# A change to a kernel

A Trainium2 kernel in raw Bass. Each change is traced through the code before it is run; then its result is given, and at the end why.

## The inputs

From the reference program:

~~~python
D_MODEL = 1024
BATCH = 1
SEQ = 128
DEPTH = 2
DEC_BATCH = 1
DEC_SEQ = 256
PAST_LEN = 128
GRID_W = 64
N_EVEN = (DEPTH + 1) // 2
N_ODD = DEPTH // 2
RMS_EPS = 1e-6
NEG_INF = -1e30
SSD_INNER = D_MODEL
SSD_HEADDIM = 64
SSD_HEADS = SSD_INNER // SSD_HEADDIM
SSD_GROUPS = 2
SSD_STATE = 128
SSD_CONV = 5
SSD_CHUNK = 128
SSD_XBC = SSD_INNER + 2 * SSD_GROUPS * SSD_STATE
HY_CH = D_MODEL
HY_ORDER = 2
HY_SHORT = 3
HY_BANDS = 16
HY_FEAT = 1 + 2 * HY_BANDS
HY_HID = 64
HY_MIN_DECAY = abs(math.log(1e-2) / 1.5)
HY_MAX_DECAY = abs(math.log(1e-2) / 0.3)
EVEN_IN = SSD_INNER + SSD_XBC + SSD_HEADS + 3 * HY_CH
EVEN_OUT = SSD_INNER + HY_CH
HEAD_DIM = 64
NA_HEADS = D_MODEL // 128
NA_WIDTH = NA_HEADS * HEAD_DIM
NA_WIN_R = 8
NA_WIN_C = 16
NA_QCB = 16
NA_KCB = NA_QCB + NA_WIN_C
MLA_HEADS = D_MODEL // 128
MLA_Q_RANK = D_MODEL // 4
MLA_KV_RANK = D_MODEL // 8
MLA_NOPE = 64
MLA_ROPE = 32
MLA_V = 64
MLA_QK = MLA_NOPE + MLA_ROPE
ROPE_FREQS = MLA_ROPE // 4
MOE_GROUPS = 4
~~~

The reference program's inputs, by name, type and shape:

~~~text
x_prompt: float32 [1, 128, 1024]
x_sample: float32 [1, 256, 1024]
state_ssd: float32 [1, 1, 2, 16, 64, 128]
cache_na_k: float32 [1, 1, 8, 128, 64]
cache_na_v: float32 [1, 1, 8, 128, 64]
cache_mla_ckv: float32 [1, 1, 128, 128]
cache_mla_krope: float32 [1, 1, 128, 32]
c: float32 [1, 1024]
c_ctx: float32 [1024]
w_ada: float32 [2, 1024, 6144]
b_ada: float32 [2, 6144]
norm_mix: float32 [2, 1024]
norm_ffn: float32 [2, 1024]
norm_final: float32 [1024]
ev_w_in: float32 [1, 1024, 5648]
ev_conv_w: float32 [1, 5, 1536]
ev_conv_b: float32 [1, 1536]
ssd_A_log: float32 [1, 2, 16]
ssd_dt_bias: float32 [1, 2, 16]
ssd_d: float32 [1, 16]
ssd_norm: float32 [1, 1024]
hy_conv_w: float32 [1, 3, 3072]
hy_conv_b: float32 [1, 3072]
hy_w1: float32 [1, 33, 64]
hy_b1: float32 [1, 64]
hy_w2: float32 [1, 64, 64]
hy_b2: float32 [1, 64]
hy_w3: float32 [1, 64, 4096]
hy_freq: float32 [1, 2, 64]
hy_bias: float32 [1, 2, 1024]
ev_w_out: float32 [1, 2048, 1024]
od_w_in: float32 [1, 1024, 1952]
mla_q_norm: float32 [1, 256]
mla_w_uq: float32 [1, 256, 768]
mla_kv_norm: float32 [1, 128]
mla_w_ukv: float32 [1, 128, 1024]
na_rel_bias: float32 [1, 8, 15, 31]
od_w_out: float32 [1, 1024, 1024]
moe_w_gr: float32 [2, 1024, 4]
moe_b_gr: float32 [2, 4]
moe_w_er: float32 [2, 1024, 32]
moe_b_er: float32 [2, 32]
moe_w_gate: float32 [2, 32, 1024, 256]
moe_w_up: float32 [2, 32, 1024, 256]
moe_w_down: float32 [2, 32, 256, 1024]
~~~

## The kernel

This version passes the check below. Parts that the changes do not touch are left out, as marked.

~~~python
from contextlib import ExitStack
import math
import numpy as np
import concourse.bass as bass
from concourse import mybir
F32 = mybir.dt.float32
I32 = mybir.dt.int32
BF16 = mybir.dt.bfloat16
ALU = mybir.AluOpType
ACT = mybir.ActivationFunctionType
AX_X = mybir.AxisListType.X
P = 128
D = 1024
KD = D // P
LP, LS = 128, 256
T = LP + LS
NT = T // P
# ... lines 18 to 26 left out
AH, AD = 8, 64
# ... lines 28 to 45 left out
HYO = [(0, 0), (1, 0), (0, 1), (1, 1)]
# ... lines 47 to 49 left out
def stream_plan():
# ... lines 51 to 60 left out
    second = [("od", b) for b in (3, 0, 1, 2)] + [("odout", b) for b in range(2)]
# ... lines 62 to 70 left out
OUT_BANK = (6, 0, 1, 4, 5, 2, 3, 7)
FILTERS_AFTER = ("hy", 2, 5)
LAST_UTK, LAST_SPEC_S, LAST_INV = ("utk", *HYO[-1], 1), ("inv", *HYO[-1], 0, 0), ("inv", *HYO[-1], 1, 1)
assert len(FIRST) % NSLOT == 3 and len(SECOND) % NSLOT == 0 and 3 * PAIRS % NSLOT == 0
TURNS = [(kind, i, g) for kind in ("na", "ml") for g in range(AH // 2) for i in ("p", 0, 1)]
# ... lines 76 to 84 left out
def bank_plan():
    j = []
    def job(name, by, block=None, bank=None):
        j.append((name, by, block, bank))
# ... lines 89 to 97 left out
    def scaled(which, t, early="", own=(None, None)):
# ... lines 99 to 165 left out
        for t, bank in ((0, 6), (2, 7)):
# ... lines 167 to 179 left out
            if turn + 1 < len(HYO):
                tokens(*HYO[turn + 1])
                filters(*HYO[turn + 1])
            job(("inv", b, o, 0, 0), "dve", None, 7)
        else:
            tokens(*HYO[0])
        if turn + 1 < len(HYO):
            job(("H", *HYO[turn + 1], 0), "dve", None, 6)
            job(("H", *HYO[turn + 1], 1), "act", None, 1)
            if turn < 0:
                job(("utk", *HYO[0], 1), "dve", None, 0)
        if turn >= 0:
            for i in range(2):
                job(("inv", b, o, 1, i), ("act", "dve")[i], None, 2 + i)
        if turn + 1 < len(HYO):
            for i, (by, bank) in enumerate((("dve", 4), ("dve", 5), ("act", 7), ("dve", 6))):
                job(("G", *HYO[turn + 1], i), by, None, bank)
    def by_token(l, t, own):
        for h in range(2):
            job(("htk", l, t, h), "rows", None, own[h])
    def outward(name, which, l):
        def own(*banks):
# ... lines 202 to 208 stand in the diff
                        job(("lg", l, 0), "dve", None, own(2, 2)[0])
        job(("lg", l, 1), "dve", None, own(6, 6)[0])
        by_token(l, 0, own(3, 1))
        scaled(which, 2, "", own(7, 0))
        by_token(l, 1, own(2, 4))
        job(("lg", l, 2), "dve", None, own(5, 5)[0])
    def moe(l):
        by_token(l, 2, (None, None))
        job(("warm", l), "none", None, 7)
        job(("pos", l), "dve", None, 4)
        job(("tbl0", l), "dve", None, 5)
        job(("tbl", l), "dve", None, 6)
        job(("MOE", l), "none")
    def spread(l):
        job(("pick", l), "act", None, 7)
        for v in range(2):
            for h in range(2):
                job(("gff", l, v, h), "weighed", None, (0, 1, 2, 7)[2 * v + h])
        for t in range(NT):
            for h in range(2):
                job(("last", l, t, h), "dve", None, (3, 4, 5, 6, 3, 4)[2 * t + h])
    outward("wout", "ffn0", 0)
    moe(0)
    spread(0)
    for t in range(NT):
        scaled("mix1", t)
    for c in range(4):
        job(("lat", c), "act", ("od", 3) if c == 3 else None)
    for c in range(8):
        job(("qk", c), "act", ("od", c // 4) if c % 4 == 3 else None)
        if c == 2:
            job(("ss", "q"), "act")
            job(("ss", "kv"), "act")
    job(("mctx",), "act")
    job(("ckvtok",), "act")
    for h in range(AH):
        job(("qm", h), "act")
# ... lines 246 to 259 stand in the diff
        if n >= 1:
            job(("mixed", n - 1), "act", None, 6 + (n - 1) % 2)
    outward("odout", "ffn1", 1)
    moe(1)
    spread(1)
    for h in range(2):
        job(("gfin", h), "dve", None, h)
    return j
PLAN = bank_plan()
JOB = {n: i for i, (n, _, _, _) in enumerate(PLAN)}
assert len(JOB) == len(PLAN)
TAKER = [by for _, by, _, _ in PLAN]
RANK = [TAKER[:i].count(TAKER[i]) + 1 for i in range(len(PLAN))]
LAST_USE = {b: i for i, (_, _, b, _) in enumerate(PLAN) if b is not None}
LAST_USE.update({("wout", b): None for b in range(3)})
assert set(LAST_USE) == set(LOADS)
def bank_order():
    at, held, banks, prior = 7, {}, [], []
    for i, (_, _, _, bank) in enumerate(PLAN):
        if bank is None:
            scan = JOB[("cb", 0)] <= i <= JOB[("ss", "ssd")]
            bank = at = (at + 1) % (FILL_BANK[1] if scan else ADA_BANK if i < JOB[("ada", 1, 11)] else 8)
        banks.append(bank)
# ... lines 283 to 286 left out
LAST_SCORES_NA = ("score", len(TURNS) // 2 - 1, 1)
LAST_MIXED = ("mixed", len(TURNS) - 1)
# ... lines 289 to 357 left out
def build_kernel(nc, A, K, outs):
    with ExitStack() as ctx:
        sems = {}
        def S(name):
            if name not in sems:
                sems[name] = ctx.enter_context(nc.semaphore(name))
            return sems[name]
# ... lines 365 to 368 left out
        hT = sb("hT", [P, KD, T])
# ... lines 370 to 375 left out
        scr = sb("scr", [P, 624])
# ... lines 377 to 380 left out
        psum = ctx.enter_context(nc.psum_tensor("bank", [P, 8, 512], F32))
# ... lines 382 to 386 left out
        after, upto = cst[:, C_GT:C_GT + P], cst[:, C_LE:C_LE + P]
        before, since = cst[:, C_LT:C_LT + P], cst[:, C_GE:C_GE + P]
        ones = cst[:, C_ONE:C_ONE + P]
        def area(at, *shape):
            n = int(np.prod(shape))
            assert at + n <= 19744, (at, shape)
            v = ar[:, at:at + n]
            if len(shape) == 2:
                v = v.rearrange("p (a b) -> p a b", a=shape[0])
            if len(shape) == 3:
                v = v.rearrange("p (a b c) -> p a b c", a=shape[0], b=shape[1])
            return v
# ... lines 399 to 402 left out
        pick = scr[:, 512:536]
# ... lines 404 to 406 left out
        nsum = scr[:, 618:624].rearrange("p (t h) -> p t h", t=NT)
        nrs = small[:, -3:]
        spare = scr[:, 511:512]
# ... lines 410 to 425 left out
        eoff = scr[:, 536:600].rearrange("p (t n) -> p t n", t=2)
# ... lines 427 to 431 left out
        dts = scr[:, 0:96].rearrange("p (d t h) -> p d t h", d=2, t=NT)
        dta = scr[:, 96:192].rearrange("p (t d h) -> p t d h", d=2, t=NT)
        wexp = scr[:, 192:384].rearrange("p (t n) -> p t n", t=NT)
        wsc = scr[:, 384:480].rearrange("p (t d h) -> p t d h", d=2, t=NT)
# ... lines 436 to 441 left out
        hview = hT[:, :, :].rearrange("p k t -> p (k t)")
        ut = hview[:, 1536:3072].rearrange("p (a b) -> p a b", a=NT)
        pq = (hview[:, 0:1024].rearrange("p (x k n) -> p x k n", x=2, k=1), area(12288, 2, 2, 512))
        pq0 = ([scr[:, 0:512], rstdw[:, :]], area(14336, 2, 2, 512))
        hre, him = (hview[:, 1024:1536], area(14336, 512), area(14848, 512)), (scr[:, 0:512], area(15360, 512), area(15872, 512))
# ... lines 447 to 463 left out
        def filt(turn, s, x, t):
            return pq[s][:, x, t, :] if turn else pq0[0][x] if s == 0 else pq0[1][:, x, t, :]
        w1t = area(14336, HY_HID)
        w2t = area(14400, P)
        featt = area(14528, T)
        fpar = area(14912, 4)
        farg = area(14916, T)
        fk = area(15300, T)
        h1 = area(15684, T)
        qT = area(0, 4, T)
        kT = area(1536, 4, 4 * P)
        vtok = area(3584, NT, 512)
        vctok = area(5120, 512)
        kctok = area(5632, 512)
        ktok = area(6144, 512)
        latT = area(6656, 4, T)
        rope = area(8192, 2, LS)
        ckvT = area(8704, 4 * P)
        qmT = area(9216, AH, T)
        kmT = area(12288, AH, 4 * P)
        vm = area(16384, 4, 512)
        ckto = area(18432, P)
# ... lines 486 to 492 stand in the diff
        mla = ring[:, 3 * SLOT:4 * SLOT]
        wuq = mla[:, 0:1536].rearrange("p (k n) -> p k n", k=2)
        wukv = mla[:, 1536:2560]
        sqq = mla[:, 2560:3328].rearrange("p (k n) -> p k n", k=2)
        sqkv, rkv = mla[:, 3328:3712], mla[:, 3712:4096]
        nbias = ring[:, 4 * SLOT:5 * SLOT].rearrange("p (i h n) -> p i h n", i=2, h=AH)
        heads_at = ring[:, 5 * SLOT:6 * SLOT]
        prob = [heads_at[:, 768 * b:768 * b + 768].rearrange("p (a n) -> p a n", a=2) for b in range(3)]
        probT = [heads_at[:, 2304 + 768 * b:3072 + 768 * b].rearrange("p (a n) -> p a n", a=2) for b in range(2)]
        qrot = heads_at[:, 0:AH * LS]
        oT = hT
        xs = hview[:, 0:2048].rearrange("p (b n) -> p b n", b=2)
        sg = hview[:, 2048:2560].rearrange("p (b n) -> p b n", b=2)
        hid = hview[:, 2560:3072].rearrange("p (b n) -> p b n", b=2)
        xsT, ob, hidT = area(0, D), area(D, D), area(18528, HID)
        htok = area(0, NT, D)
        onehots = [area(at, NT, T // 2).bitcast(BF16) for at in (3072, 3984)]
        rmask = area(3648, NT * E // 2).bitcast(BF16)
        rtok = area(3696, 3 * NT * E).bitcast(BF16).rearrange("p (c t e x) -> p c t e x", c=2, t=NT, x=3)
        rsc = area(4608, 1500)
        ahead = [area(6144 + SLOT * i, SLOT) for i in range(3)]
        yg = [area(6144 + 2048 * t, 2, D) for t in range(NT)]
        gff_row, gfin_row = area(12288, 2, D)[0:1, :, :], area(2048, D)[0:1, :]
        wr = area(19456, KD, NG + E)
        before16, ones16 = scr[:, 420:484].bitcast(BF16), scr[:, 512:576].bitcast(BF16)
        slotrow = scr[:, 0:T]
        rbias = scr[:, T:T + NG + E]
# ... lines 520 to 523 left out
        tbli = scr[:, 512:608].bitcast(I32)
        scati = area(18432, 96).bitcast(I32)
        late = area(2048, SLOT)
        idxc = scr[:, 608:612].bitcast(I32)
        ysw = scr[:, 612:618]
# ... lines 529 to 537 left out
        def cols(t):
            return slice(t * P, (t + 1) * P)
# ... lines 540 to 544 left out
        done = S("pe_done")
        taken = {x: S(x + "_took") for x in ("act", "dve", "rows", "turn")}
        def full(eng, *name):
            eng.wait_ge(done, JOB[name] + 1)
        def took(eng, *name):
            i = JOB[name]
            if TAKER[i] == "none" and name[0] == "U":
                i += 1
            if TAKER[i] == "weighed":
                eng.wait_ge(S("weighed"), 2 * NT * name[1] + 4 * name[2] + name[3] + 1)
            elif TAKER[i] == "first":
                first_taken(eng, name[3], 3)
            elif TAKER[i] != "none":
                eng.wait_ge(taken[TAKER[i]], RANK[i])
# ... lines 559 to 561 left out
        def bank(*name):
            return banks[BANK[JOB[name]]]
# ... lines 564 to 572 left out
        def block_source(b):
# ... lines 574 to 584 left out
            if b[0] == "od":
# ... lines 586 to 588 left out
        def block_view(b):
            s = slot(LOAD_AT[b])
            if b == ("od", 3):
                return s[:, 0:8 * 416].rearrange("p (k n) -> p k n", k=8)
            return s.rearrange("p (k n) -> p k n", k=4 if b[0] == "wout" else 8)
# ... lines 594 to 608 left out
        def _(sp):
# ... lines 610 to 612 left out
            def static_load(k, first_after_experts):
# ... lines 614 to 620 left out
                sp.dma_start(block_view(LOADS[k]), block_source(LOADS[k])).then_inc(S("full%d" % s), 16)
# ... lines 622 to 627 left out
            def ahead_load(l, part):
                if part == 2:
                    sp.wait_ge(done, JOB[("xn", "ffn%d" % l, NT - 1, 1)] + 1)
                elif l == 0:
                    sp.wait_ge(done, JOB[LAST_UTK if part == 0 else LAST_INV] + 1)
                else:
                    sp.wait_ge(done, JOB[LAST_MIXED] + 1)
                    sp.wait_ge(S("cache_out"), 64)
                sp.dma_start(halves(ahead[part]), expert_source(l, AHEAD, part)).then_inc(expert_sem(l, 2, part), 16)
            def first_load(l, m, part):
# ... lines 638 to 641 left out
                elif l == 0 and s == HY_LENT:
                    sp.wait_ge(done, JOB[LAST_INV] + 1)
                elif l == 1 and s >= 3:
                    sp.wait_ge(done, JOB[(("vm", 3), LAST_SCORES_NA, LAST_MIXED)[s - 3]] + 1)
# ... lines 646 to 713 left out
            for k in range(n1 - 1):
                if k == first_k:
                    sp.dma_start(block_view(LOADS[k])[:, 0:4, :], block_source(LOADS[k])[:, 0:4, :]).then_inc(S("first_x_in"), 16)
# ... lines 717 to 722 left out
                if k == LOAD_AT[("ada", 0, 3)]:
                    sp.dma_start(block_view(("xbc", 0))[:, 4:8, :], block_source(("xbc", 0))[:, 4:8, :])\
# ... lines 725 to 735 left out
        def _(pe):
            state = {"i": 0}
            def open_bank(*name):
                i = state["i"]
                assert PLAN[i][0] == name, (PLAN[i][0], name)
                state["i"] += 1
                if PRIOR[i] is not None:
                    took(pe, *PLAN[PRIOR[i]][0])
                return banks[BANK[i]]
            def mm(out, lhsT, rhs, start, stop_):
                return nc.tensor.matmul(out, lhsT, rhs, start=start, stop=stop_, skip_group_check=True)
# ... lines 747 to 749 left out
            def arrived(b):
                k = LOAD_AT[b]
                pe.wait_ge(S("full%d" % (k % NSLOT)), 16 * (k // NSLOT + 1))
# ... lines 753 to 757 left out
            def ada(l, b0):
                for b in (b0, b0 + 1):
# ... lines 760 to 762 left out
                    arrived(("ada", l, b))
                    if (l, b) == (1, 0):
                        pe.wait_ge(S("silc"), 2)
                    w = block_view(("ada", l, b))
# ... lines 767 to 789 left out
            def scaled(which, t):
                for h in range(2):
                    ps = open_bank("xn", which, t, h)
                    pe.wait_ge(S("xn%d" % h), NT * NORMS.index(which) + t + 1)
                    for c in range(4):
                        last = tr(ps[:, cols(c)], xn[which][:, t, cols(4 * h + c)])
# ... lines 796 to 799 left out
            def first_ada_block(b, j):
                ps = open_bank("adaw", 0, b)
                arrived(("ada", 0, b))
                w = block_view(("ada", 0, b))
# ... lines 804 to 815 left out
            def first_scaled(t, h):
                ps = open_bank("xn", "mix0", t, h)
                pe.wait_ge(S("xn%d" % h), t + 1)
                for c in range(4):
                    last = tr(ps[:, cols(c)], xn["mix0"][:, t, cols(4 * h + c)])
                last.then_inc(done, 1)
            def first_x(c, h):
                w = block_view(("xbc", 0))
                for k in range(4 * h, 4 * h + 4):
                    if c == 0:
                        first_taken(pe, h, k % 4)
                    last = mm(bank("xbc", c)[:, 0:T], w[:, k, c * P:(c + 1) * P], hT[:, k, :], k == 0, k == KD - 1)
# ... lines 828 to 856 left out
            arrived(("xbc", 0))
# ... lines 858 to 861 left out
            for c in range(4, KX):
                if c % 4 == 0:
                    arrived(("xbc", c // 4))
                project(("xbc", c), block_view(("xbc", c // 4)), c % 4 * P, hT)
# ... lines 866 to 868 left out
            for t in range(NT):
                for k in range(KD):
                    last = mm(ps[:, t * HEADS:(t + 1) * HEADS], hT[:, k, t * P:(t + 1) * P], wdtt[:, k, :], k == 0, k == KD - 1)
# ... lines 872 to 882 left out
            for c in range(KD):
                if c % 4 == 0:
                    arrived(("z", c // 4))
                project(("z", c), block_view(("z", c // 4)), c % 4 * P, hT)
# ... lines 887 to 958 left out
            def hy_ahead(n):
                for c, k in ahead[:n]:
                    if k == 0:
                        took(pe, *PLAN[PRIOR[JOB[("hy", 0, c)]]][0])
                    mm(bank("hy", 0, c)[:, 0:T], block_view(("hy", 0, 0))[:, k, c * P:(c + 1) * P], hT[:, k, :], k == 0, False)
                del ahead[:n]
            chunk_scores(0)
            arrived(("hy", 0, 0))
# ... lines 967 to 979 left out
            def product(t, h, k):
                act_at = szT[:, k, cols(t)] if k < KD else hyT[:, k - KD, cols(t)]
                return mm(banks[OUT_BANK[2 * t + h]], act_at, block_view(("wout", k // 4))[:, k % 4, wide(h)], k == 0, k == 2 * KD - 1)
            def first_states():
                pe.wait_ge(S("yn"), KD)
                arrived(("wout", 0))
                arrived(("wout", 1))
# ... lines 987 to 990 left out
            def tokens(b, o):
# ... lines 992 to 994 left out
                for t in (0, 2):
                    ps = open_bank("utk", b, o, t)
                    for c in range(4):
                        last = tr(ps[:, cols(c)], src[:, b * 4 + c, cols(t)])
                    last.then_inc(done, 1)
            def middle_tokens(b, o):
                src = u0T if o == 0 else p1T
                ps = open_bank("utk", b, o, 1)
                for c in range(4):
                    last = tr(ps[:, cols(c)], src[:, b * 4 + c, cols(1)])
                last.then_inc(done, 1)
            def filters(turn, b, o):
                for i, (s, x, t) in enumerate(HY_FILTERS):
                    ps = open_bank("PQ", b, o, s, x, t)
                    mm(ps[:, :], (hsP, hsQ)[x][:, cols(s + t)], w3s[:, b, o, :], True, True).then_inc(done, 1)
# ... lines 1010 to 1031 left out
            def prompt_back(turn, b, o):
                pe.wait_ge(S("spec"), 3 * turn + 1)
                ps = open_bank("inv", b, o, 0, 0)
                for c in range(4):
                    for x in range(2):
                        last = mm(ps[:, cols(c)], yspec[0][:, x, cols(c)], dft0[:, 2 + x, :], x == 0, x == 1)
                last.then_inc(done, 1)
            def sample_back(turn, b, o):
                pe.wait_ge(S("spec"), 3 * turn + 3)
                for i in range(2):
                    ps = open_bank("inv", b, o, 1, i)
                    for c in range(4):
                        for k in range(2):
                            x = (k + 1 - i) % 2
                            last = mm(ps[:, cols(c)], yspec[1 + k][:, x, cols(c)], dft1_back[:, 2 * k + x, :], k == 0, k == 1)
                    last.then_inc(done, 1)
            for q in range(3):
                for c in range(KD):
                    if c % 4 == 0:
                        arrived(("hy", q, c // 4))
                    if q == 0 and c < 2:
                        open_bank("hy", 0, c)
                        mm(bank("hy", 0, c)[:, 0:T], block_view(("hy", 0, 0))[:, KD - 1, c * P:(c + 1) * P], hT[:, KD - 1, :], False, True)\
                            .then_inc(done, 1)
                    else:
                        project(("hy", q, c), block_view(("hy", q, c // 4)), c % 4 * P, hT)
# ... lines 1058 to 1072 left out
                    if (q, c) == GATES_AFTER:
                        for l in range(2):
                            ps = open_bank("gr", l)
                            took(pe, "ada", l, 11)
                            for i in range(4):
                                g, v = divmod(i, 2)
                                last = tr(ps[0:KD, cols(i)], mod[:, l, 16 + 24 * g:24 + 24 * g, v])
# ... lines 1080 to 1098 left out
                    sample_response(turn + 1, *HYO[turn + 1])
            def after_half(l, t, h):
                if h == 0 and t:
                    scaled("ffn%d" % l, t - 1)
                    if t == 2:
                        router(l, 0)
            def first_outward():
                for b in range(3):
                    arrived(("wout", b))
                    if b == 2:
                        took(pe, *LAST_INV)
                    for t in range(1 if b < 2 else 0, NT):
                        for h in range(2):
                            if b == 0:
                                took(pe, *PLAN[PRIOR[JOB[("wout", t, h)]]][0])
                            for k in range(4 * b, 4 * b + 4):
                                last = product(t, h, k)
                    last.then_inc(S("wout_used"), 1)
                arrived(("wout", 3))
                for t in range(NT):
                    for h in range(2):
                        open_bank("wout", t, h)
                        for k in range(12, 16):
# ... lines 1122 to 1136 stand in the diff
                by_token(l, 0)
                scaled("ffn%d" % l, 2)
            def router(l, t):
                ps = open_bank("lg", l, t)
                pe.wait_ge(S("router_in%d" % l), 16 * 5)
                mixer_input("ffn%d" % l, t)
                for k in range(KD):
                    last = mm(ps[:, 0:NG + E], hT[:, k, cols(t)], wr[:, k, :], k == 0, k == KD - 1)
                last.then_inc(done, 1)
            def heat(ps, n):
                for i in range(n):
                    last = mm(ps[:, 0:2 * P], ident, cst[:, 0:2 * P], True, True)
                return last
            def by_token(l, t):
                mixer_input("ffn%d" % l, t)
                for h in range(2):
                    ps = open_bank("htk", l, t, h)
                    for c in range(4):
                        last = tr(ps[:, cols(c)], hT[:, h * 4 + c, cols(t)])
                    last.then_inc(done, 1)
            first_outward()
            last_norm(0)
            def moe(l):
# ... lines 1160 to 1271 left out
                for t in range(NT):
                    last = tr(ps[:, cols(t)], pick_tok[:, t, :])
# ... lines 1274 to 1301 left out
            lat_w = block_view(("od", 3))
            def latent(c, t0, t1):
                m, col = (QK, QR + P - AD) if c == 3 else (P, c * P)
                for k in range(KD):
                    last = mm(bank("lat", c)[0:m, t0 * P:t1 * P], lat_w[:, k, col:col + m], hT[:, k, t0 * P:t1 * P], k == 0, k == KD - 1)
# ... lines 1307 to 1313 left out
            arrived(("od", 3))
# ... lines 1315 to 1323 left out
            for c in range(8):
                if c % 4 == 0:
                    arrived(("od", c // 4))
                project(("qk", c), block_view(("od", c // 4)), c % 4 * P, hT)
                if c == 2:
                    sum_squares("q", sqq, 2)
                    ps = open_bank("ss", "kv")
                    pe.wait_ge(S("sq"), sq_base("kv") + 1)
                    mm(ps[:, 0:T], ones, sqkv, True, True).then_inc(done, 1)
            ps = open_bank("mctx")
            pe.wait_ge(S("mctx_in"), 16 * 2)
            pe.wait_ge(S("kr0"), 1)
            tr(ps[:, 0:P], ckctok)
            tr(ps[0:QK, P:2 * P], kr96).then_inc(done, 1)
            ps = open_bank("ckvtok")
            pe.wait_ge(S("ckvn"), 1)
            tr(ps[:, 0:P], ckvT[:, 0:P])
            tr(ps[:, P:P + QK], latT[0:QK, 3, 0:P]).then_inc(done, 1)
            took(pe, "mctx")
            pe.wait_ge(S("qn"), 2)
            pe.wait_ge(S("wmla_in"), 16 * 2)
            for h in range(AH):
                ps = open_bank("qm", h)
                for k in range(2):
                    last = mm(ps[0:QK, 0:T], wuq[:, k, h * QK:(h + 1) * QK], latT[:, k, :], k == 0, k == 1)
                last.then_inc(done, 1)
                ps = open_bank("km", h)
                mm(ps[0:AD, :], wukv[:, h * 2 * AD:h * 2 * AD + AD], ckvT, True, True).then_inc(done, 1)
            for t in range(4):
# ... lines 1353 to 1365 stand in the diff
                last = tr(ps[:, c * P:(c + 1) * P], kT[:, c, 0:P])
            last.then_inc(done, 1)
            ps = open_bank("kctx")
            pe.wait_ge(S("nactx_in"), 16 * 5)
            for c in range(4):
                last = tr(ps[:, c * P:(c + 1) * P], kctok[:, c * P:(c + 1) * P])
            last.then_inc(done, 1)
            def scores(n):
                kind, i, g = TURNS[n]
                q0 = 0 if i == "p" else LP + i * P
                ps = [open_bank("score", n, a) for a in range(2)]
                if kind == "na":
                    if n == 0:
                        took(pe, "kctx")
                    nk = P if i == "p" else LS + P
                    k0 = 0 if i == "p" else LP
                    for a in range(2):
                        hp = slice(a * AD, (a + 1) * AD)
                        last = mm(ps[a][:, 0:nk], qT[hp, g, q0:q0 + P], kT[hp, g, k0:k0 + nk], True, i == "p")
                        if i == "p":
                            last.then_inc(done, 1)
                    if i != "p":
                        if g == 0:
                            pe.wait_ge(S("nmasked"), i + 1)
                        for a in range(2):
                            mm(ps[a][:, 0:LS], rev, nbias[:, i, 2 * g + a, :], False, True).then_inc(done, 1)
                    return
                if g == 0 and i == "p":
                    pe.wait_ge(S("roped"), 2)
                for a in range(2):
                    h = 2 * g + a
                    keys = kmT[0:QK, h, 0:P] if i == "p" else kmT[0:QK, h, P:4 * P]
                    mm(ps[a][:, 0:(P if i == "p" else 3 * P)], qmT[0:QK, h, q0:q0 + P], keys, True, True).then_inc(done, 1)
            def turned(n):
                nk = 1 if TURNS[n][1] == "p" else 3
                pe.wait_ge(S("prob"), n + 1)
                for a in range(2):
                    ps = open_bank("turned", n, a)
                    for j in range(nk):
                        last = tr(ps[:, j * P:(j + 1) * P], prob[n % 3][:, a, j * P:(j + 1) * P])
                    last.then_inc(done, 1)
            def mixed(n):
                kind, i, g = TURNS[n]
                nk = 1 if i == "p" else 3
                ps = open_bank("mixed", n)
                for a in range(2):
                    took(pe, "turned", n, a)
                for j in range(nk):
                    for a in range(2):
                        hv = slice((2 * g + a) * AD, (2 * g + a + 1) * AD)
                        if kind == "na":
                            v = vctok[:, hv] if j == 2 else vtok[:, j if i == "p" else 1 + j, hv]
                        else:
# ... lines 1419 to 1432 stand in the diff
        @block.scalar
        def _(act):
            A_ = nc.scalar.activation
            def take_cst():
                act.dma_start(cst[:, :], K["k_cst"]).then_inc(S("cst_in"), 16)
            for i, tile in enumerate(ROWS):
                at = 0
                for name, n in tile:
                    src = A[name]
                    if len(src.shape) == 1:
                        src = src.rearrange("(r p) -> r p", p=P)
                    elif len(src.shape) == 2:
                        src = src.rearrange("a (r p) -> (a r) p", p=P)
                    else:
                        src = src.rearrange("a b (r p) -> (a b r) p", p=P)
                    act.dma_start(prow[at:at + n, i, :], src).then_inc(S("cond_in" if at + n <= 2 * KD and i == 0 else "rows_in"), 16)
                    at += n
                    if i == 0 and at == 2 * KD:
                        take_cst()
            def root(which, width):
                full(act, "ss", which)
                A_(rstd, bank("ss", which)[:, 0:T], ACT.Sqrt, bias=eps[:, 0:1], scale=1.0 / width).then_inc(taken["act"], 1)
# ... lines 1455 to 1468 left out
            def take_scaled(which, t):
# ... lines 1470 to 1473 left out
                for c in range(4):
                    last = A_(hT[:, c, cols(t)], bank("xn", which, t, 0)[:, cols(c)], ACT.Identity, scale=gmod[:, i, c, v:v + 1],
# ... lines 1476 to 1509 left out
            for g in range(2):
# ... lines 1511 to 1514 left out
                for c, t in FIRST_MOD["act"]:
                    k, v = 4 * g + c, min(t, 1)
                    A_(hT[:, k, cols(t)], bank("xn", "mix0", t, g)[:, cols(c)], ACT.Identity, scale=gmod[:, 0, k, v:v + 1],
# ... lines 1518 to 1565 left out
            def take_state(d):
                for g in range(2):
# ... lines 1568 to 1571 left out
                    act.dma_start(outs[2][0, 0, d, g * 8:(g + 1) * 8].rearrange("(c h) q n -> (h q) c n", h=2), stout)\
# ... lines 1573 to 1648 left out
            def moe(l):
                which, name = "ffn%d" % l, ("wout", "odout")[l]
# ... lines 1651 to 1661 left out
                for t in range(NT):
# ... lines 1663 to 1666 left out
                    act.dma_start(rows_d[l][cols(t), :], htok[:, t, :]).then_inc(S("rows_out"), 16)
# ... lines 1668 to 1739 left out
                dst = qT[:, c, :] if c < 4 else kT[:, c - 4, 0:T]
                A_(dst, bank("qk", c)[:, 0:T], ACT.Copy).then_inc(taken["act"], 1)
                if c == 2:
                    root("q", QR)
                    full(act, "ss", "kv")
                    A_(rkv, bank("ss", "kv")[:, 0:T], ACT.Sqrt, bias=eps[:, 0:1], scale=1.0 / P).then_inc(taken["act"], 1)
            full(act, "mctx")
            A_(ckvT[:, T:T + P], bank("mctx")[:, 0:P], ACT.Copy)
            for h in range(AH):
                last = A_(kmT[AD:QK, h, T:T + P], bank("mctx")[AD:QK, P:2 * P], ACT.Copy)
            last.then_inc(taken["act"], 1)
            full(act, "ckvtok")
            A_(ckto, bank("ckvtok")[:, 0:P], ACT.Copy)
            A_(krto, bank("ckvtok")[:, P:P + QK], ACT.Copy).then_inc(taken["act"], 1)
            took(act, "ckvtok")
            act.dma_start(outs[5][0, 0], ckto).then_inc(S("cache_out"), 16)
            act.dma_start(outs[6][0, 0], krto[:, AD:QK]).then_inc(S("cache_out"), 16)
            for h in range(AH):
                full(act, "qm", h)
                A_(qmT[0:QK, h, :], bank("qm", h)[0:QK, 0:T], ACT.Copy).then_inc(taken["act"], 1)
                full(act, "km", h)
                A_(kmT[0:AD, h, :], bank("km", h)[0:AD, :], ACT.Copy).then_inc(taken["act"], 1)
# ... lines 1762 to 1777 stand in the diff
                scale = (AD if kind == "na" else QK) ** -0.5
                act.wait_ge(S("negm"), n + 1)
                if n >= 3:
                    full(act, "turned", n - 3, 1)
                for a in range(2):
                    A_(prob[b][:, a, 0:w], bank("score", n, a)[:, 0:w], ACT.Exp, bias=nrows[:, b, 1, a:a + 1], scale=scale,
                       accum_out=nrows[:, b, 2, a:a + 1]).then_inc(taken["act"], 1)
            def take_turned(n):
                w = (1 if TURNS[n][1] == "p" else 3) * P
                full(act, "turned", n, 0)
                if n >= 2:
                    full(act, "mixed", n - 2)
                A_(probT[n % 2][:, 0, 0:w], bank("turned", n, 0)[:, 0:w], ACT.Copy).then_inc(taken["turn"], 1)
            def take_mixed(n):
                kind, i, g = TURNS[n]
# ... lines 1793 to 1799 stand in the diff
                    exps(n + 2)
                if n >= 1:
                    take_mixed(n - 1)
            moe(1)
            for t in range(NT):
                dst = outs[0][0] if t == 0 else outs[1][0, (t - 1) * P:t * P, :]
                for h in range(2):
                    act.wait_ge(S("fin%d" % t), h + 1)
                    act.dma_start(dst[:, wide(h)], xR[:, t, wide(h)]).then_inc(S("y_out"), 16)
            act.wait_ge(S("y_out"), 16 * NT * 2)
            act.wait_ge(S("cache_out"), 64)
        @block.vector
        def _(dve):
            TT, TS, STT = nc.vector.tensor_tensor, nc.vector.tensor_scalar, nc.vector.scalar_tensor_tensor
            COPY, RED = nc.vector.tensor_copy, nc.vector.tensor_reduce
            link = Chain(dve, "dve_chain")
            mult, add, sub = ALU.mult, ALU.add, ALU.subtract
            def col(name, i):
                return par[:, PAR[name] + i:PAR[name] + i + 1]
            def take(ins):
                ins.then_inc(taken["dve"], 1)
            def over(ap, n, last=True):
                if last:
# ... lines 1823 to 1850 left out
            def take_scaled(which, t):
# ... lines 1852 to 1854 left out
                for c in range(4):
                    last = TS(hT[:, 4 + c, cols(t)], bank("xn", which, t, 1)[:, cols(c)], gmod[:, i, 4 + c, v:v + 1],
# ... lines 1857 to 1886 left out
            for g in range(2):
                first_mod(g)
                full(dve, "xn", "mix0", 1, g)
                for c, t in FIRST_MOD["dve"]:
                    k, v = 4 * g + c, min(t, 1)
                    TS(hT[:, k, cols(t)], bank("xn", "mix0", t, g)[:, cols(c)], gmod[:, 0, k, v:v + 1],
# ... lines 1893 to 2101 left out
            def prompt_gate(b, o):
                full(dve, "inv", b, o, 0, 0)
                dst = (p1T if o == 0 else hyT)[:, 4 * b:4 * b + 4, cols(0)]
                take(TT(dst, dst, by_chunk(bank("inv", b, o, 0, 0)[:, :]), mult))
            def sample_gate(b, o):
# ... lines 2107 to 2110 left out
                near, far = dst[:, :, cols(1)], dst[:, :, cols(2)]
# ... lines 2112 to 2140 left out
            def moe(l):
                which, name = "ffn%d" % l, ("wout", "odout")[l]
# ... lines 2143 to 2293 left out
            def top_scores(n):
                kind, i, g = TURNS[n]
                b, w = n % 3, (1 if i == "p" else 3) * P
                scale = (AD if kind == "na" else QK) ** -0.5
                for a in range(2):
                    full(dve, "score", n, a)
                if n >= 3:
                    took(dve, "score", n - 3, 1)
                b0 = BANK[JOB[("score", n, 0)]]
                link(RED(nrows[:, b, 0, :], psum[:, b0:b0 + 2, 0:w], AX_X, ALU.max))
                TS(nrows[:, b, 1, :], nrows[:, b, 0, :], -scale, None, mult).then_inc(S("negm"), 1)
            def normalise(n):
                b, w = n % 3, (1 if TURNS[n][1] == "p" else 3) * P
                for a in range(2):
                    took(dve, "score", n, a)
                link(nc.vector.reciprocal(nrows[:, b, 3, :], nrows[:, b, 2, :]))
                for a in range(2):
                    last = TS(prob[b][:, a, 0:w], prob[b][:, a, 0:w], nrows[:, b, 3, a:a + 1], None, mult)
                last.then_inc(S("prob"), 1)
            def take_turned(n):
                w = (1 if TURNS[n][1] == "p" else 3) * P
                full(dve, "turned", n, 1)
                if n >= 2:
                    full(dve, "mixed", n - 2)
# ... lines 2318 to 2331 left out
            COPY(kmT[AD:QK, :, 0:T], over(latT[AD:QK, 3, :], AH, False)).then_inc(S("roped"), 1)
# ... lines 2333 to 2339 left out
            took(dve, "qm", AH - 1)
            full(dve, "qk", 7)
            qr = qmT[AD:QK, :, LP:T]
            qrv = qrot[AD:QK, :].rearrange("p (h n) -> p h n", h=AH)
            for h in range(AH):
                last = nc.vector.stream_shuffle(qrv[:, h, :], qr[:, h, :], SWAP)
            link(last)
            TT(qrv, qrv, over(sin, AH, False), mult)
            link(TT(qr, qr, over(cos, AH, False), mult))
            TT(qr, qr, qrv, add).then_inc(S("roped"), 1)
            dve.wait_ge(S("roped"), 2)
            for n in range(-2, len(TURNS)):
                if n >= 0:
                    normalise(n)
                if n + 2 < len(TURNS):
# ... lines 2355 to 2367 left out
        def _(pool):
# ... lines 2369 to 2403 left out
            for which, (block, b) in enumerate(((LOADS[HY_PARAMS[0]], 0), (LOADS[HY_PARAMS[1]], 1))):
                pool.wait_ge(done, LAST_USE[block] + 1)
                if which == 0:
                    for j in range(2):
                        for o in range(2):
                            dma(w3s[j * HY_HID:(j + 1) * HY_HID, :, o, :], w3[:, j, o, :].rearrange("a (b n) -> a b n", b=2))\
                                .then_inc(S("hypar0_in"), 16)
                else:
                    for o in range(2):
                        dma(hyb[:, :, o, :], A["hy_bias"][0, o].rearrange("(b n) -> b n", b=2).partition_broadcast(P))\
                            .then_inc(S("hypar1_in"), 16)
                dma(decay[b], K["k_decay"][:, :, b * 512:(b + 1) * 512].rearrange("t p n -> p t n")).then_inc(S("hypar%d_in" % which), 16)
            pool.wait_ge(S("hypar0_in"), 16 * 5)
            for turn, (b, o) in enumerate(HYO):
                if turn == 1:
                    pool.wait_ge(S("hypar1_in"), 16 * 3)
                for j, (s, x, t) in enumerate(HY_FILTERS):
                    if turn and j % 2 == 0:
                        i = j // 2
                        took(pool, "U", *HYO[turn - 1], min(i, 1), max(i - 1, 0), 1)
                        y1 = yspec[i][:, 1, :]
                        nc.gpsimd.tensor_tensor(y1, y1, yadd[(3 * turn - 3 + i) % 2], ALU.add).then_inc(S("spec"), 1)
                    took(pool, "PQ", b, o, s, x, t)
# ... lines 2427 to 2433 stand in the diff
                if l == 1:
                    pool.wait_ge(S("cache_out"), 64)
                gate_row(0)
                sem = S("router_in%d" % l)
                dma(wr[:, :, 0:NG], A["moe_w_gr"][l].rearrange("(k p) n -> p k n", p=P)).then_inc(sem, 16)
                dma(wr[:, :, NG:NG + E], A["moe_w_er"][l].rearrange("(k p) n -> p k n", p=P)).then_inc(sem, 16)
                dma(rbias[:, 0:NG], A["moe_b_gr"][l].partition_broadcast(P)).then_inc(sem, 16)
                dma(rbias[:, NG:NG + E], A["moe_b_er"][l].partition_broadcast(P)).then_inc(sem, 16)
                dma(slotrow, K["k_slots"]).then_inc(sem, 16)
                for dst, src in ((before16, before), (ones16, ones)):
                    nc.gpsimd.tensor_copy(dst, src)
                took(pool, ("wout", "odout")[l], 0, 1)
                gate_row(1)
                full(pool, "htk", l, NT - 1, 1)
                nc.gpsimd.memset(xs, 0.0).then_inc(S("xs0"), 1)
                pool.wait_ge(S("xs0"), l + 1)
                def gather(n, b):
                    if not (isinstance(n, int) and n < 2):
                        pool.wait_ge(S("x_ps%d" % l), n - 1)
                    pool.wait_ge(S("table"), 2 * l + (1 if isinstance(n, int) else 2))
                    if isinstance(n, int):
                        at = tbli[:, n:n + 1]
                        pool.wait_ge(S("rows_out"), 16 * NT * (l + 1))
# ... lines 2457 to 2509 left out
            dma(kctok.rearrange("p (h c) -> p h c", h=AH), A["cache_na_k"][0, 0].rearrange("h t c -> t h c")).then_inc(S("nactx_in"), 16)
            dma(vctok.rearrange("p (h c) -> p h c", h=AH), A["cache_na_v"][0, 0].rearrange("h t c -> t h c")).then_inc(S("nactx_in"), 16)
# ... lines 2512 to 2528 left out
            for i in range(2):
                for h in range(AH):
                    bias_load(i, h)
            pool.wait_ge(S("nactx_in"), 16 * 5)
            for i in range(2):
                pool.wait_ge(S("nbias"), 16 * 2 * AH * 2)
                nc.gpsimd.tensor_tensor(nbias[:, i], nbias[:, i], nmask[:, i, :].unsqueeze(1).to_broadcast([P, AH, LS]), ALU.add)\
# ... lines 2536 to 2542 left out
_OUTS = [(1, LP, D), (1, LS, D), (1, 1, 2, HEADS, HDIM, STATE), (1, 1, AH, LP, AD), (1, 1, AH, LP, AD),
         (1, 1, LP, P), (1, 1, LP, ROPE)]
def kernel(**inputs):
# ... lines 2546 to 2550 left out
    arrays, given, consts, outs = {}, {}, {}, []
    for name in _INS:
        a = _np.ascontiguousarray(inputs[name])
        arrays[f"in_{name}_dram"] = a
        given[name] = nc.dram_tensor(f"in_{name}_dram", a.shape, _mybir.dt.from_np(a.dtype), kind="ExternalInput").ap()
    for name, a in host_constants().items():
        a = _np.ascontiguousarray(a)
        arrays[f"in_{name}_dram"] = a
        consts[name] = nc.dram_tensor(f"in_{name}_dram", a.shape, _mybir.dt.from_np(a.dtype), kind="ExternalInput").ap()
    for i, shape in enumerate(_OUTS):
        outs.append(nc.dram_tensor(f"out_{i}_dram", shape, _mybir.dt.float32, kind="ExternalOutput").ap())
    build_kernel(nc, given, consts, outs)
    r = _run(nc, [arrays], core_ids=[0])
    return tuple(r.results[0][f"out_{i}_dram"] for i in range(len(_OUTS)))
~~~

## The check

Each version is built for the chip and then run in the instruction-level simulator with its race detector on. The run must end, and the outputs must be finite and agree with the reference within bounds. A version can fail by a data race, a semaphore race, a deadlock, NaN or inf, wrong values, a read of memory that it has not written, or a refusal by the build. The simulator fills memory that was never written with NaN and refuses most reads of bytes that still belong to an earlier tile.

## Change 1, to the kernel above

~~~diff
--- before.py
+++ after.py
@@ -202,7 +202,10 @@
             return tuple(OUT_BANK[b] for b in banks) if l == 0 else (None, None)
         for t in range(NT):
             for h in range(2):
-                job((name, t, h), "dve", (name, 3 if l == 0 else h) if t == NT - 1 else None, OUT_BANK[2 * t + h] if l == 0 else None)
+                if l == 1 and t == 0:
+                    continue
+                job((name, t, h), "dve", (name, 3 if l == 0 else h) if t == NT - 1 else None,
+                    OUT_BANK[2 * t + h] if l == 0 else 2 + h if t == 1 else None)
                 if h == 0 and t:
                     scaled(which, t - 1, "", own(*((6, 7), (0, 1))[t - 1]))
                     if t == 2:
@@ -246,14 +249,19 @@
         job(("km", h), "act")
     for t in range(4):
         job(("vm", t), "act")
+    job(("ktok",), "act", None, 4)
+    job(("kctx",), "act", None, 5)
+    for n in range(2):
+        for a in range(2):
+            job(("score", n, a), "act", None, 2 * n + a)
     for t in range(NT):
-        job(("v", t), "act", ("od", 2) if t == 2 else None)
-    job(("ktok",), "act")
-    job(("kctx",), "act")
-    for n in range(-2, len(TURNS) + 1):
+        job(("v", t), "act", ("od", 2) if t == 2 else None, (6, 7, 4)[t])
+    for n in range(len(TURNS) + 1):
         if n + 2 < len(TURNS):
             for a in range(2):
                 job(("score", n + 2, a), "act", None, (n + 2) % 2 * 2 + a)
+        if n >= len(TURNS) - 1:
+            job(("odout", 0, n - len(TURNS) + 1), "dve", None, n - len(TURNS) + 1)
         if 0 <= n < len(TURNS):
             job(("turned", n, 0), "turn", None, 4)
             job(("turned", n, 1), "dve", None, 5)
@@ -486,7 +494,7 @@
         krto = area(18560, QK)
         ckctok = area(18656, P)
         kr96 = area(18784, QK)
-        nrows = area(18880, 3, 4, 2)
+        nrows = scr[:, 576:600].rearrange("p (b x a) -> p b x a", b=3, x=4)
         krot = area(18904, LS)
         rev = area(19160, P)
         nmask = scr[:, 0:512].rearrange("p (i n) -> p i n", i=2)
@@ -1122,15 +1130,19 @@
                             last = product(t, h, k)
                         last.then_inc(done, 1)
                         after_half(0, t, h)
+            def outward_half(t, h):
+                ps = open_bank("odout", t, h)
+                if t == 0:
+                    arrived(("odout", h))
+                for k in range(KD):
+                    if k == KD - 1:
+                        took(pe, "mixed", len(TURNS) - 3 + t)
+                    last = mm(ps[:, :], oT[:, k, cols(t)], block_view(("odout", h))[:, k, :], k == 0, k == KD - 1)
+                last.then_inc(done, 1)
             def second_outward():
-                for t in range(NT):
+                for t in range(1, NT):
                     for h in range(2):
-                        ps = open_bank("odout", t, h)
-                        if t == 0:
-                            arrived(("odout", h))
-                        for k in range(KD):
-                            last = mm(ps[:, :], oT[:, k, cols(t)], block_view(("odout", h))[:, k, :], k == 0, k == KD - 1)
-                        last.then_inc(done, 1)
+                        outward_half(t, h)
                         after_half(1, t, h)
             def last_norm(l):
                 router(l, 1)
@@ -1353,13 +1365,6 @@
                 ps = open_bank("vm", t)
                 rhs = wukv.rearrange("p (h c) -> p h c", h=AH)[:, :, AD:2 * AD]
                 mm(ps[:, :].rearrange("p (h c) -> p h c", h=AH), ckvT[:, t * P:(t + 1) * P], rhs, True, True).then_inc(done, 1)
-            arrived(("od", 2))
-            for t in range(NT):
-                ps = open_bank("v", t)
-                w = block_view(("od", 2))
-                for k in range(KD):
-                    last = mm(ps[:, :], hT[:, k, t * P:(t + 1) * P], w[:, k, :], k == 0, k == KD - 1)
-                last.then_inc(done, 1)
             ps = open_bank("ktok")
             took(pe, "qk", 7)
             for c in range(4):
@@ -1419,14 +1424,26 @@
                             v = vm[:, j if i == "p" else 1 + j, hv]
                         last = mm(ps[a * AD:(a + 1) * AD, 0:P], v, probT[n % 2][:, a, j * P:(j + 1) * P], j == 0, j == nk - 1)
                 last.then_inc(done, 1)
-            for n in range(-2, len(TURNS) + 1):
+            for n in range(2):
+                scores(n)
+            arrived(("od", 2))
+            for t in range(NT):
+                ps = open_bank("v", t)
+                w = block_view(("od", 2))
+                for k in range(KD):
+                    last = mm(ps[:, :], hT[:, k, t * P:(t + 1) * P], w[:, k, :], k == 0, k == KD - 1)
+                last.then_inc(done, 1)
+            for n in range(len(TURNS) + 1):
                 if n + 2 < len(TURNS):
                     scores(n + 2)
-                if 0 <= n < len(TURNS):
+                if n >= len(TURNS) - 1:
+                    outward_half(0, n - len(TURNS) + 1)
+                if n < len(TURNS):
                     turned(n)
+                if n == 1:
+                    took(pe, "v", NT - 1)
                 if n >= 1:
                     mixed(n - 1)
-            took(pe, *LAST_MIXED)
             second_outward()
             last_norm(1)
             moe(1)
@@ -1762,16 +1779,12 @@
             for t in range(4):
                 full(act, "vm", t)
                 A_(vm[:, t, :], bank("vm", t)[:, :], ACT.Copy).then_inc(taken["act"], 1)
-            for t in range(NT):
-                full(act, "v", t)
-                A_(vtok[:, t, :], bank("v", t)[:, :], ACT.Copy).then_inc(taken["act"], 1)
             full(act, "ktok")
             A_(ktok, bank("ktok")[:, :], ACT.Copy).then_inc(taken["act"], 1)
             full(act, "kctx")
             A_(kT[:, :, T:T + P], bank("kctx")[:, :].rearrange("p (c n) -> p c n", c=4), ACT.Copy).then_inc(taken["act"], 1)
             took(act, "kctx")
             act.dma_start(outs[3][0, 0].rearrange("h t c -> t h c"), ktok.rearrange("p (h c) -> p h c", h=AH)).then_inc(S("cache_out"), 16)
-            act.dma_start(outs[4][0, 0].rearrange("h t c -> t h c"), vtok[:, 0, :].rearrange("p (h c) -> p h c", h=AH)).then_inc(S("cache_out"), 16)
             def exps(n):
                 kind, i, g = TURNS[n]
                 b, w = n % 3, (1 if i == "p" else 3) * P
@@ -1793,7 +1806,14 @@
                 q0 = 0 if i == "p" else LP + i * P
                 full(act, "mixed", n)
                 A_(oT[:, (0 if kind == "na" else 4) + g, q0:q0 + P], bank("mixed", n)[:, 0:P], ACT.Copy).then_inc(taken["act"], 1)
-            for n in range(-2, len(TURNS) + 1):
+            for n in range(2):
+                exps(n)
+            for t in range(NT):
+                full(act, "v", t)
+                A_(vtok[:, t, :], bank("v", t)[:, :], ACT.Copy).then_inc(taken["act"], 1)
+            took(act, "v", 0)
+            act.dma_start(outs[4][0, 0].rearrange("h t c -> t h c"), vtok[:, 0, :].rearrange("p (h c) -> p h c", h=AH)).then_inc(S("cache_out"), 16)
+            for n in range(len(TURNS) + 1):
                 if 0 <= n < len(TURNS):
                     take_turned(n)
                 if n + 2 < len(TURNS):
@@ -2427,7 +2447,7 @@
                     at = filt(turn, s, x, t)
                     nc.gpsimd.tensor_tensor(at, at, decay[b][:, s + t, :], ALU.mult).then_inc(S("pq"), 1)
             def moe(l):
-                took(pool, *(LAST_INV if l == 0 else LAST_MIXED))
+                took(pool, *(LAST_INV if l == 0 else LAST_SCORES_NA))
                 def gate_row(v):
                     dma(grow, gates_d[l, 0, v].partition_broadcast(P)).then_inc(S("gates_in"), 16)
                 pool.wait_ge(S("gates_out"), 16 * 2)
~~~

### Trace

**Step 1. Hunks in order.**
- bank_plan: `odout` (0,h) leaves `outward`; (1,h) gets banks 2 and 3.
- bank_plan: ktok bank 4, kctx 5, scores 0 and 1 before v, v on 6, 7, 4; `("odout",0,h)` at n = 23 and 24 on banks 0 and 1.
- `nrows`: from area 18880 to scr 576:600.
- PE: `outward_half` is new, `second_outward` starts at t = 1; the v matmuls move behind `scores(0)` and `scores(1)`; `took(pe, *LAST_MIXED)` goes; `took(pe, "v", NT - 1)` is added at n = 1.
- ACT: v copies and the vtok DMA move behind `exps(0)` and `exps(1)`.
- Pool: moe(1) starts at LAST_SCORES_NA.

**Step 2. Does PE open jobs in PLAN order?** TURNS has 2·4·3 = 24 entries. PLAN: ktok, kctx, four scores, v0 to v2, then per n: score n+2, odout, turned, mixed n−1. PE: the same. At n=0: score 2, turned 0. At n=1: score 3, turned 1, mixed 0. At n=22: turned 22, mixed 21. At n=23: odout(0,0), turned 23, mixed 22. At n=24: odout(0,1), mixed 23. Afterwards odout(1,0), xn(ffn1,0), odout(1,1), as `outward` lists them. The assert in `open_bank` holds on the printed lines.

**Step 3. ACT ranks.** Plan order of "act" jobs: ktok, kctx, scores 0 and 1, v0 to v2, then scores n+2 and mixed n−1. ACT takes ktok, kctx, exps(0), exps(1), v, then `exps(n + 2)` and `take_mixed(n - 1)`. Equal. "turn" is its own semaphore.

**Step 4. DVE ranks.** Let odout(0,0) have rank X; PLAN then gives turned(23,1) X+1 and odout(0,1) X+2. The DVE loop takes turned(23,1) in its attention loop and odout only in `moe(1)`, so the real increments are turned → X, odout(0,0) → X+1, odout(0,1) → X+2. Is a wait met too early, or never? `mixed(23)` waits for X+1, which implies turned(23,1) was copied; it comes once DVE takes odout(0,0), a job PE finished before turned(23). odout(0,1) is issued before mixed(23) as well. A wait for odout(0,0) at X would be early, but the next user of bank 0 is behind mixed(23) on PE, which already waited for X+1. Pool's `took(pool, ..., 0, 1)` waits for X+2, the true count. The swap costs time and no order.

**Step 5. Does DVE reach its take of odout(0,0)?** It presumably needs the gate row from Pool. The old `took(pool, LAST_MIXED)` would have closed a cycle: mixed(23) waits for DVE, DVE for the row, Pool for mixed(23). Now Pool waits for score(11,1), `gates_out` and `cache_out` 64. The four cache DMAs are all issued before ACT's loop: ckto, krto, ktok, vtok. No cycle there. The DVE lines of `moe` are left out, so a further dependency cannot be seen.

**Step 6. Operands of odout t=0.** Chunk k of cols(0) comes from prompt turns: k=0..3 from turns 0,3,6,9, k=4..7 from 12,15,18,21. Chunk 7 is covered by `took(pe, "mixed", len(TURNS) - 3 + t)` = 21. Chunk 6 needs turn 18: `open_bank("mixed", 20)` reuses bank 6 and waited for 18. At t=1 the wait is for 22, at t=2 for 23; turns 19 and 20 are covered by bank reuse for mixed 21 and 22. The removed LAST_MIXED wait is thus replaced. Weights: `arrived(("odout", h))` stands at t=0 for each h.

**Step 7. Banks.** odout(0,0) on bank 0 and (0,1) on bank 1 follow score(22), taken by ACT at n=20. score(23) sits on 2 and 3, the prior of odout(1,h). v2 on bank 4 waits for ktok; turned(0,0) waits for v2, turned(0,1) for kctx, mixed(0) for v0, all through PRIOR. The exponent reads a score bank after `negm`, which DVE posts after its own reduce of it. No engine pair meets in a bank.

**Step 8. v moved.** oT aliases hT, so mixed(0) results overwrite what v reads. PE finishes matmuls in program order, and `full(act, "mixed", 0)` puts the write behind v. mixed(0) reads vtok: `took(pe, "v", NT - 1)` at n=1 precedes it. scores(0) needs kT: `took(pe, "qk", 7)` and `took(pe, "kctx")` remain. Could od 2 share slot 5 with prob? `full(dve, "qk", 7)` before qrot suggests that od 1 had slot 5; with FIRST leaving remainder 3, od 3, 0, 1, 2 fall on slots 3, 4, 5, 0 for six slots. The slot function is left out, but the fit is consistent. LAST_USE follows the new v index by itself.

**Step 9. Start of the pipeline.** ACT's exps(0) needs DVE's negm, which needs roped and scores(0); neither needs v. scores(1) waits for nmasked from Pool, whose printed waits name no v job.

**Step 10. nrows at scr 576:600.** 3·4·2 = 24 columns, fits. nmask ends at 512 and ones16 at 576, so Pool's early copies miss it. eoff 536:600 and tbli 512:608 overlap, but both also overlap ones16, so neither survives from one layer to the next. The DVE lines that rewrite `tbli` are left out; they stand in moe after the attention loop, by which time exps(23) has been awaited in `normalise(23)`.

**Step 11. Pool's early writes during the mla turns.** slotrow 0:384, rbias from 384 and before16 420:484 cover nmask, whose adds finished before score(11). wr lies at 19456:19744, past rev, which ends at 19288. `grow` is defined in unseen lines; rev and krot are dead after LAST_SCORES_NA, and ckto and krto are behind `cache_out`. Other tenants cannot be checked.

**Step 12. DVE writes before mixed(23).** Only vm, probT and oT cols(2) are still live. hT cols(0) is rewritten only after xn, issued behind odout(0,1). Part 2 of `ahead_load` (14336 to 18432) waits for the last xn of ffn, which suggests that xn lies there; its t=0 row of 1024 then ends at or before 16384, where vm starts. Its t=1 row follows odout(1,h), after mixed(23).

**Step 13. Weighing.** No fault is found. The riskiest access is the new read of oT cols(0) beside running attention turns, closed by `took(pe, "mixed", len(TURNS) - 3 + t)`. The swapped DVE ranks are harmless through PE order. What remains is the place of `grow` and the hidden DVE waits. The forecast is a pass.

Verdict before the run: it passes the check (chance of passing: 77 in 100).

### Result

The version passed the check. It also gave the right result on a Trainium2 chip.

## Why change 1 passed

A near version failed with a data race:

~~~text
RaceCondition: Single-core race (core 0)
WRITE(scr) without proper synchronization with prior op READ(scr) which is Pool instruction #196, but this WRITE is only synchronized with Pool instructions through #158.
Prior Instruction I-8703 :  PL TensorTensor wait:S[nbias]>=512 out=[dt.float32@ring_set+18432:[[24576, 128], [1, 2048]]] in=[dt.float32@ring_set+18432:[[24576, 128], [1, 2048]], dt.float32@scr_set+256:[[624, 128], [0, 8], [1, 256]]] op=AluOpType.add  update:S[nmasked]++1
[cut]
~~~

From that version to this one:

~~~diff
--- before.py
+++ after.py
@@ -495,5 +495,5 @@
         ckctok = area(18656, P)
         kr96 = area(18784, QK)
-        nrows = scr[:, 484:508].rearrange("p (b x a) -> p b x a", b=3, x=4)
+        nrows = scr[:, 576:600].rearrange("p (b x a) -> p b x a", b=3, x=4)
         krot = area(18904, LS)
         rev = area(19160, P)
~~~

The place most easily broken is the new home of `nrows`. Pool adds `nmask[:, i, :]` (scr 0:512) into `nbias`, and in the printed lines only a PE wait orders other engines' work behind it: `pe.wait_ge(S("nmasked"), i + 1)` for `i != "p"` with `g == 0`. Turn 0 is a prompt turn and has no such wait, so DVE's first `RED(nrows[:, b, 0, :], ...)` can run while Pool still reads. Turn 1 waits for one add, and turn 2 is the first to wait for both.

`scr[:, 576:600]` shares no column with `nmask`. It starts where `ones16` (512:576) ends and lies past `before16` (420:484).

The near version's 484:508 avoids both of those copies but lies inside `nmask[:, 1, :]`. Its message names the prior read: Pool's add with input `scr_set+256`, 256 columns wide, that is columns 256:512. The writer's instruction is cut off, but the two versions differ only in the place of `nrows`, so it is a write of `nrows`. Which one is not shown; DVE's early `RED` fits, since for turns 0 and 1 its printed waits, such as `full(dve, "score", n, a)`, follow nothing behind the second add.

The deciding rule comes from the message and the code: a write needs a semaphore path from the earlier read of the same bytes on another engine.

The early output projection holds through `took(pe, "mixed", len(TURNS) - 3 + t)`: 21, 22, 23.

The trace in hindsight. Step 10 decided it: "nmask ends at 512 and ones16 at 576" places `nrows` clear of both. It did not say that turns 0 and 1 run before the second mask add is awaited, which makes that boundary matter.

Step 12 is false: "Only vm, probT and oT cols(2) are still live". `oT` cols(1) is live too, since `outward_half(1, h)` reads it after mixed(23).

Steps 5, 8, 10, 11 and 12 rested partly on left-out lines: the DVE `moe` waits, the slot function, the writes of `eoff` and `tbli`, `grow`, and the place of `xn`. The pass settles these doubts for the simulator. The chip run shows a right result, not the order of each access.

To carry over. When a small buffer moves into shared scratch, list every view over the new columns with its readers on other engines, and check that even the first write, before the loop's later waits, is ordered after them or shares no column.
